# A change to a kernel

A Trainium2 kernel in Tile. Each change is traced through the code before it is run; then its result is given, and at the end why.

## The inputs

From the reference program:

~~~python
D_MODEL = 1024
BATCH = 1
SEQ = 256
DEPTH = 1
HEAD_DIM = 64
N_HEADS = 4
BRANCH_W = N_HEADS * HEAD_DIM
N_BRANCH = 4
Q_BLOCK = 128
CMP_BLOCK = 32
SEL_BLOCK = 64
SEL_TOPK = 16
NSA_WINDOW = 512
SWA_WINDOW = 128
SWA_KV_HEADS = 2
RET_CHUNK = 128
RMS_EPS = 1e-6
LN_EPS = 1e-5
NEG_INF = -1e30
TINY = 1e-30
FORCED_SCORE = 1e4
IN_WIDTHS = (
    BRANCH_W, 6 * HEAD_DIM, 3 * N_HEADS, BRANCH_W,
    BRANCH_W, SWA_KV_HEADS * HEAD_DIM, SWA_KV_HEADS * HEAD_DIM, BRANCH_W,
    BRANCH_W, BRANCH_W, BRANCH_W, BRANCH_W,
    BRANCH_W, BRANCH_W, BRANCH_W, BRANCH_W,
)
IN_W = sum(IN_WIDTHS)
IN_OFFSETS = tuple(int(v) for v in np.cumsum(IN_WIDTHS)[:-1])
DEPTH_2 = 2
N_A_LAYERS = DEPTH_2 // 2
N_B_LAYERS = DEPTH_2 - N_A_LAYERS
CONV_WIDTH = 31
DIFF_HEADS = 8
DIFF_HEAD_DIM = 64
DIFF_V_DIM = 2 * DIFF_HEAD_DIM
ROT_DIM = DIFF_HEAD_DIM // 4
ROPE_THETA = 500000.0
MEM_TOKENS = 256
MEM_HEADS = 4
MEM_HEAD_DIM = D_MODEL // MEM_HEADS
SUBLN_EPS = 1e-5
def setup_inputs(seed=0):
    out = dict(first_inputs(seed))
    for name, value in second_inputs(seed + 1).items():
        if name != "x":
            out[name + "_2"] = value
    return out
def setup_inputs(seed=0):
    import zlib
    import numpy as np
    out = dict(_drawn_inputs(seed))
    spreads = {}
    factors = {'b_ada': 3.063,
     'norm_g': 3.098,
     'cmp_pos': 8.0,
     'sink': 8.0,
     'norm_mix_2': 3.468,
     'norm_mem_2': 8.0,
     'norm_ffn_2': 3.117,
     'norm_final_2': 2.963,
     'conv_b_pw1_2': 5.93,
     'conv_ln_g_2': 2.907,
     'conv_ln_b_2': 5.5,
     'conv_b_pw2_2': 3.209,
     'kv_norm_2': 4.857,
     'diff_lambda_k1_2': 4.685,
     'diff_lambda_k2_2': 5.248,
     'diff_subln_g_2': 6.195}
    for name, (base, spread) in spreads.items():
        noise = np.random.default_rng([zlib.crc32(name.encode()), seed]).standard_normal(out[name].shape)
        drawn = base * np.exp(spread * noise) if base else spread * noise
        out[name] = jnp.asarray(drawn.astype(out[name].dtype))
    for name, factor in factors.items():
        out[name] = (out[name] * factor).astype(out[name].dtype)
    return out
~~~

## The kernel

This version passes the check below. Parts that the changes do not touch are left out, as marked.

~~~python
import math
from contextlib import ExitStack
import numpy as np
import concourse.bass as bass
import concourse.tile as tile
from concourse import mybir
F32 = mybir.dt.float32
F32R = mybir.dt.float32r
I32 = mybir.dt.int32
AF = mybir.ActivationFunctionType
ALU = mybir.AluOpType
AX = mybir.AxisListType
PSUM = bass.MemoryType.PSUM
P = 128
D = 1024
S = 256
HID = 2816
UW = 2048
TINY = 1e-30
NEG = -8e30
LAMBDA_INIT = 0.8 - 0.6 * math.exp(-0.3)
A_Q, A_KV, A_G, A_Z = 0, 256, 640, 652
B_Q, B_K, B_V, B_Z = 908, 1164, 1292, 1420
C_Q, C_K, C_V, C_Z = 1676, 1932, 2188, 2444
D_Q, D_K, D_V, D_Z = 2700, 2956, 3212, 3468
def _cols(*spans):
    return np.concatenate([np.arange(a, a + n) for a, n in spans])
# ... lines 28 to 42 left out
_START = "mm" + "am" * 12 + "mm"
def _units():
    u = []
    def fm(key, mat, n, cols=None):
        for j in range(0, n, 256):
            u.append((f"{key}{j // 256}", mat, cols, 0, 8, j, min(256, n - j)))
    def tm(key, mat, n, cols=None, nw=512):
        for j in range(0, n, nw):
            for k in range(2):
                u.append((f"{key}{j // nw}k{k}", mat, cols, 4 * k, 4, j, min(nw, n - j)))
# ... lines 53 to 64 left out
    todo = [(i, n) for i in range(4) for n in range(2)]
# ... lines 66 to 76 left out
    def mem_ffn(i):
        tm(f"mq{i}_", f"mem_w_q{i}", D)
        tm(f"mo{i}_", f"mem_w_o{i}", D)
        for j in range(HID // 256):
            u.append((f"fg{i}_{j}", f"ffn_w_gate{i}", None, 0, 8, 256 * j, 256))
            u.append((f"fu{i}_{j}", f"ffn_w_up{i}", None, 0, 8, 256 * j, 256))
            u.append((f"fd{i}_{j}", f"ffn_w_down{i}", None, 2 * j, 2, 0, D))
# ... lines 84 to 90 left out
UNITS = _units()
UIDX = {u[0]: i for i, u in enumerate(UNITS)}
_COLS = [("c", 8), ("b_ada", 24), ("norm_g", 8), ("b_pw1", 16), ("b_dw", 8), ("w_dw", 256),
# ... lines 94 to 96 left out
COFF, NCOL = {}, 0
# ... lines 98 to 100 left out
_ROWS = ["final_g", "norm_final", "b_pw2", "small"]
ROFF = {n: i for i, n in enumerate(_ROWS)}
_TABS = [("ident", 128), ("cau", 256), ("strict", 128), ("cmpb", 64), ("cmpm", 16), ("invf", 8), ("eye32", 32)]
TOFF, NTAB = {}, 0
# ... lines 105 to 107 left out
def _tables():
# ... lines 109 to 124 left out
    tab["eye32"] = 0.5 * np.tile(np.eye(32), (4, 1))
# ... lines 126 to 134 left out
def _fm(v):
    return np.asarray(v).reshape(-1, P).T
# ... lines 137 to 148 left out
    for i, (_, m, cols, k0, kc, n0, nw) in enumerate(UNITS):
# ... lines 150 to 180 left out
    tabs, bias, dec = _tables()
# ... lines 182 to 184 left out
def body(ctx, tc, a, out, dbg=None):
    nc = tc.nc
    dbg = dbg or {}
    V, A, T, SY = nc.vector, nc.scalar, nc.tensor, nc.sync
    cp = ctx.enter_context(tc.tile_pool(name="cp", bufs=1))
    ring = ctx.enter_context(tc.tile_pool(name="ring", bufs=1))
    acts = ctx.enter_context(tc.tile_pool(name="acts", bufs=1))
    sm = ctx.enter_context(tc.tile_pool(name="sm", bufs=3))
    pm = ctx.enter_context(tc.tile_pool(name="pm", bufs=4, space=PSUM))
    pa = ctx.enter_context(tc.tile_pool(name="pa", bufs=4, space=PSUM))
    dr = ctx.enter_context(tc.tile_pool(name="dr", bufs=1, space=bass.MemoryType.DRAM))
    uid = [0]
    def nm(s):
        uid[0] += 1
        return f"{s}_{uid[0]}"
    def tl(pool, tag, w, bufs=1, dt=F32):
        return pool.tile([P, w], dt, tag=tag, name=nm(tag), bufs=bufs)
    def smt(tag, w):
        return sm.tile([P, w], F32, tag=tag, name=nm(tag), bufs=3)
    def mmp():
        return pm.tile([P, 512], F32, tag="mm", name=nm("mm"))
    def atp():
        return pa.tile([P, 512], F32, tag="at", name=nm("at"))
    def dump(name, ap):
        if name in dbg:
            SY.dma_start(dbg[name], ap)
    tabs = cp.tile([P, NTAB], F32, name="tabs")
    cols = cp.tile([P, NCOL], F32, name="cols")
    srow = cp.tile([P, 320], F32, name="srow")
    x = cp.tile([P, 2, D], F32, name="x")
    def tab(n):
        return tabs[:, TOFF[n]:TOFF[n] + dict(_TABS)[n]]
    def col(n, i=0, w=1):
        return cols[:, COFF[n] + i:COFF[n] + i + w]
    ident = tab("ident")
    def bcrow(n):
        t = tl(sm, "bc", D, 2)
        SY.dma_start(t, a["rows"][ROFF[n]:ROFF[n] + 1, :].to_broadcast([P, D]))
        return t
    def raw_unit(key):
        i = UIDX[key]
        kc, nw = UNITS[i][4], UNITS[i][6]
        t = tl(ring, "raw", UW, 3)
        SY.dma_start(t[:, :kc * nw], a["w"][i, :, :kc * nw])
        return t, kc, nw
    def split_into(hi, lo, src):
        A.copy(hi, src)
        V.tensor_tensor(lo, src, hi.bitcast(F32), ALU.subtract)
    def unit(key):
        t, kc, nw = raw_unit(key)
        r = []
        step = D if kc == 8 or kc * nw == D else kc * nw // 2
        for s in range(0, kc * nw, step):
            hi, lo = tl(ring, "whi", D, 5, F32R), tl(ring, "wlo", D, 5, F32R)
            split_into(hi[:, :step], lo[:, :step], t[:, s:s + step])
            r.append(tuple(z[:, :step].rearrange("p (k n) -> p k n", n=P if kc == 8 else nw) for z in (hi, lo)))
        return r
    def fmv(t):
        return t.rearrange("p (b k t) -> p b k t", b=2, k=8)
    def new_act():
        return fmv(tl(acts, "act", UW, 4, F32R)), fmv(tl(acts, "act", UW, 4, F32R))
    def to_fm(o, act, w):
        (xh, xl), (wh, wl) = act, w
        for k in range(8):
            for i, (w_, x_) in enumerate(((wh, xh), (wh, xl), (wl, xh))):
                T.matmul(o, w_[:, k, :], x_[:, :, k, :], start=k == 0 and i == 0, stop=k == 7 and i == 2)
    def to_tm(o, act, b, ws, nsl=slice(None)):
        xh, xl = act
        tot = sum(w[0].shape[1] for w in ws)
        k = 0
        for wh, wl in ws:
            for kk in range(wh.shape[1]):
                for i, (x_, w_) in enumerate(((xh, wh), (xl, wh), (xh, wl))):
                    T.matmul(o, x_[:, b, k, :], w_[:, kk, nsl], start=k == 0 and i == 0, stop=k == tot - 1 and i == 2)
                k += 1
    def tm_phase(key, act, fin, nb=2):
        for n in range(nb):
            ws = unit(f"{key}{n}k0") + unit(f"{key}{n}k1")
            nw = ws[0][0].shape[2]
            for b in range(2):
                p = mmp()
                to_tm(p[:, :nw], act, b, ws)
                fin(b, n, p)
    MAGIC = 0x5F3759DF - (1 << 22) - (1 << 31)
    def rsqrt(hv, n):
        y = smt(f"rsy{n}", n)
        t = smt(f"rst{n}", n)
        V.tensor_scalar(t.bitcast(I32), hv.bitcast(I32), 1, None, ALU.logical_shift_right)
        V.tensor_scalar(y.bitcast(I32), t.bitcast(I32), -1, MAGIC, ALU.mult, ALU.add)
        for _ in range(3):
            V.tensor_tensor(t, y, y, ALU.mult)
            V.tensor_tensor(t, t, hv, ALU.mult)
            y2 = smt(f"rsy{n}", n)
            V.scalar_tensor_tensor(y2, t, 1.5, y, ALU.subtract, ALU.mult)
            y = y2
        return y
    def transposes(srcs):
        p = atp()
        for c, s in enumerate(srcs):
            T.transpose(p[:, c * P:(c + 1) * P], s, ident)
        return p[:, :len(srcs) * P]
    def k_t(p):
        return p.rearrange("p (k t) -> p k t", t=P)
    def chunks(src, c0, n=4):
        return [src[:, (c0 + c) * P:(c0 + c + 1) * P] for c in range(n)]
    def tm_to_act(act, b, src):
        for c0 in (0, 4):
            p = k_t(transposes(chunks(src, c0)))
            split_into(act[0][:, b, c0:c0 + 4, :], act[1][:, b, c0:c0 + 4, :], p)
    def x_acts(*gains):
        r = [new_act() for _ in gains]
        for n in range(2):
            for b in range(2):
                p = k_t(transposes(chunks(x[:, b, :], 4 * n)))
                for act, g in zip(r, gains):
                    f = tl(sm, "xs", 512, 3)
                    V.tensor_tensor(k_t(f), p, g[:, 4 * n:4 * n + 4, None].to_broadcast([P, 4, P]), ALU.mult)
                    split_into(act[0][:, b, 4 * n:4 * n + 4, :], act[1][:, b, 4 * n:4 * n + 4, :], k_t(f))
        return r
    def x_stat(b, eps=1e-6):
        ss, hv = smt("ss", 2), smt("hv", 1)
        for n in range(2):
            A.activation(tl(sm, "junk", 512, 1), x[:, b, n * 512:n * 512 + 512], AF.Square, accum_out=ss[:, n:n + 1])
        V.tensor_tensor(hv, ss[:, 0:1], ss[:, 1:2], ALU.add)
        V.tensor_scalar(hv, hv, 0.5 / D, 0.5 * eps, ALU.mult, ALU.add)
        return rsqrt(hv, 1)
    def over_partitions(r):
        t = tl(sm, "rbc", 256, 2)
        A.copy(t, transposes([z.to_broadcast([P, P]) for z in r]))
        return t
    def transposed(pool, pieces, bufs=3):
        r = []
        for s in range(0, len(pieces), 4):
            part = pieces[s:s + 4]
            p = transposes(part)
            t = tl(pool, "pt", 512, bufs)
            (A.copy if (s // 4) % 2 == 0 else V.tensor_copy)(t[:, :P * len(part)], p)
            r += chunks(t, 0, len(part))
        return r
    def fin_half(b, n, p, scale=0.5):
        nsl = slice(n * 512, n * 512 + 512)
        V.scalar_tensor_tensor(x[:, b, nsl], p, scale, x[:, b, nsl], ALU.mult, ALU.add)
    def fin_add(b, n, p):
        nsl = slice(n * 512, n * 512 + 512)
        V.tensor_tensor(x[:, b, nsl], p, x[:, b, nsl], ALU.add)
    FMAX = -3.0e38
    kvd = [[dr.tile([P, UW], F32, name=f"kvd{i}{j}") for j in range(2)] for i in range(2)]
    rope = cp.tile([P, 2, 2, 8], F32, name="rope")
    lam = cp.tile([P, 1], F32, name="lam")
    subg = cp.tile([P, 1], F32, name="subg")
    gq = cp.tile([P, 8], F32, name="gq")
    with tc.tile_pool(name="p0", bufs=1) as p0:
# ... lines 337 to 380 left out
        csil = p0.tile([P, 8, 32], F32, name="csil")
        V.tensor_copy(csil, ct[:, :, None].to_broadcast([P, 8, 32]))
        mod = cp.tile([P, 24], F32, name="mod")
# ... lines 384 to 412 left out
        gs = cp.tile([P, 8], F32, name="gs")
        V.scalar_tensor_tensor(gs, mod[:, 8:16], 1.0, col("norm_g", 0, 8), ALU.add, ALU.mult)
        hact = new_act()
# ... lines 416 to 424 left out
        posi = cp.tile([P, 2], I32, name="posi")
        SY.dma_start(posi, a["posn"])
        posf = cp.tile([P, 2], F32, name="posf")
# ... lines 428 to 431 left out
        BIGC = float(1.5 * 2 ** 23)
# ... lines 433 to 445 left out
        r1, r2 = smt("turns", 16), smt("turns", 16)
# ... lines 447 to 462 left out
    with tc.tile_pool(name="p1", bufs=1) as p1:
# ... lines 464 to 468 left out
        vt = p1.tile([P, 2, 512], F32, name="vt")
        dvt = p1.tile([P, 2, 268], F32, name="dvt")
        def fm_unit(key):
            p = mmp()
            for j, w in enumerate(unit(key + "0")):
                to_fm(p[:, j * 256:j * 256 + 256], hact, w)
            return p
# ... lines 476 to 498 left out
        cs = p1.tile([P, 4, 32], F32, name="cs")
# ... lines 500 to 505 left out
        kc = p1.tile([P, 8], F32, name="kc")
# ... lines 507 to 509 left out
        vcbd = p1.tile([P, 256], F32, name="vcbd")
# ... lines 511 to 518 left out
        def fin_z(i):
            def fin(b, n, p):
                z = p1.tile([P, 512], F32, name=nm("z"))
                zt = tl(p1, "t2", 512, 5)
                A.activation(zt, p, AF.Tanh, scale=0.5)
                V.scalar_tensor_tensor(z, zt, 1.0, p, ALU.add, ALU.mult)
                sz[i][b], sz[i + 1][b] = z[:, :256], z[:, 256:]
            return fin
        tm_phase("zab", hact, fin_z(0), 1)
        tm_phase("zcd", hact, fin_z(2), 1)
        tg = p1.tile([P, 2, 12], F32, name="tg")
        A.activation(tg, dvt[:, :, 256:268], AF.Tanh, scale=0.5)
        yh, yl = (tl(acts, "act", UW, 4, F32R).rearrange("p (i b k t) -> p i b k t", i=4, b=2, k=2) for _ in range(2))
        def finish_branch(i, b, o, sc):
            y = tl(p1, "y", 256, 2)
            V.scalar_tensor_tensor(y, o, sc, sz[i][b], ALU.mult, ALU.mult)
            dump(f"y{i}{b}", y)
            split_into(yh[:, i, b], yl[:, i, b], k_t(transposes(chunks(y, 0, 2))))
        def t2():
            return tl(p1, "t2", 512, 5)
        def half(i):
            return slice(64 * i, 64 * i + 64)
# ... lines 541 to 594 left out
        def scores(qn, kn, b, half_of, chunk_of, kchunk_of):
            nk = P * (b + 1)
            ps, n, r = [atp(), atp()], [0, 0], []
            for h in range(4):
                hf = half_of(h)
                o = ps[hf][:, n[hf] * 256:n[hf] * 256 + nk]
                n[hf] += 1
                T.matmul(o, qk[qn][half(hf), chunk_of(h), b * P:b * P + P], qk[kn][half(hf), kchunk_of(h), :nk])
                r.append(o)
            return r
        def weigh(b, av, col_of):
            todo = [(h, kb) for h in range(4) for kb in range(b + 1)]
            pts = transposed(p1, [av[h][:, kb * P:(kb + 1) * P] for h, kb in todo])
            o = atp()
            for (h, kb), pt in zip(todo, pts):
                c = col_of(h)
                T.matmul(o[:, half(h)], pt, vt[:, kb, c:c + 64], start=kb == 0, stop=kb == b)
            return o[:, :256]
        def h_d(t):
            return t.rearrange("p (h d) -> p h d", d=64)
        def swa(b):
# ... lines 616 to 698 left out
        swab = swat.rearrange("p (h k) -> p h k", h=4)
        def fm_pair(key, n0, c0, n1=None, c1=None):
            p = fm_unit(key)
            for n, c, j, cpy in ((n0, c0, 0, A.copy), (n1, c1, 1, V.tensor_copy)):
                if n:
                    if n not in qk:
                        qk[n] = f2()
                    cpy(qk[n][:, c, :], p[:, 256 * j:256 * j + 256])
# ... lines 707 to 717 left out
        mgd = tl(p1, "mgd", UW).rearrange("p (b n) -> p b n", b=2)
        tms = {}
        def merge_gate(i, n):
            ws = unit(f"mg{i}_{n}k0") + unit(f"mg{i}_{n}k1")
            tv = tms[i, n] = tl(p1, "tm", D, 3).rearrange("p (b n) -> p b n", b=2)
            for b in range(2):
                p = mmp()
                to_tm(p, hact, b, ws)
                A.activation(tv[:, b], p, AF.Tanh, scale=0.5)
        def project(i, n):
            w = unit(f"br{i}_{n}")
            nsl = slice(n * 512, n * 512 + 512)
            tv = tms.pop((i, n))
            for b in range(2):
                p = mmp()
                to_tm(p, (yh[:, i], yl[:, i]), b, w)
                if i == 0:
                    V.scalar_tensor_tensor(mgd[:, b, nsl], tv[:, b], 1.0, p, ALU.add, ALU.mult)
                else:
                    t = t2()
                    V.scalar_tensor_tensor(t, tv[:, b], 1.0, p, ALU.add, ALU.mult)
                    V.tensor_tensor(mgd[:, b, nsl], mgd[:, b, nsl], t, ALU.add)
        todo = [(i, n) for i in range(4) for n in range(2)]
        for k, (i, n) in enumerate(todo):
            merge_gate(i, n)
            if k > 1:
                project(*todo[k - 2])
        project(*todo[6])
        project(*todo[7])
        dump("mgd", mgd)
        gact = new_act()
        for b in range(2):
            tm_to_act(gact, b, mgd[:, b, :])
        gateb = tl(p1, "tm", D, 3)
        for c0 in (0, 4):
            A.copy(gateb[:, c0 * P:(c0 + 4) * P], transposes([gq[:, c0 + c:c0 + c + 1].to_broadcast([P, P]) for c in range(4)]))
        def fin_out(b, n, p):
            nsl = slice(n * 512, n * 512 + 512)
            t = t2()
            V.tensor_tensor(t, p, gateb[:, nsl], ALU.mult)
            V.tensor_tensor(x[:, b, nsl], x[:, b, nsl], t, ALU.add)
        tm_phase("wo", gact, fin_out)
    fgm = smt("fgm", 8)
    V.tensor_tensor(fgm, col("final_g", 0, 8), col("norm_mix0", 0, 8), ALU.mult)
    hact, = x_acts(fgm)
    fg, bp = bcrow("final_g"), bcrow("b_pw2")
    rr = []
    for b in range(2):
        r1 = x_stat(b)
        V.scalar_tensor_tensor(x[:, b, :], x[:, b, :], r1, fg, ALU.mult, ALU.mult)
        dump("x1", x)
        r = smt("r12", 1)
        V.tensor_tensor(r, r1, x_stat(b), ALU.mult)
        rr.append(r)
    rbc = over_partitions(rr)
    for b in range(2):
        V.tensor_tensor(x[:, b, :], x[:, b, :], bp, ALU.add)
    with tc.tile_pool(name="p2", bufs=1) as p2:
        bgh = p2.tile([P, 8], F32, name="bgh")
        V.tensor_scalar(bgh, col("b_pw1", 8, 8), 0.5, None, ALU.mult)
        u = p2.tile([P, 8, 288], F32, name="u")
        V.memset(u[:, :, 0:30], 0.0)
        V.memset(u[:, :, 286:288], 0.0)
        cacc = p2.tile([P, 8, 256], F32, name="cacc")
        eye32 = tab("eye32")[:, None, :].to_broadcast([P, 32, 32])
        for j in range(4):
# ... lines 784 to 796 left out
            rep = p2.tile([P, 4, 2, 284], F32, tag="rep", name=nm("rep"), bufs=2)
# ... lines 798 to 805 left out
            for jj in range(2):
                c = 2 * j + jj
                wd = p2.tile([P, 8, 4, 32], F32, tag="wd", name=nm("wd"), bufs=2)
# ... lines 809 to 820 left out
        sact = new_act()
        for b in range(2):
# ... lines 823 to 833 left out
            for c0 in (0, 4):
                p = transposes(chunks(v, c0))
                t, z = tl(p2, "lnt", 512, 2), tl(p2, "lnz", 512, 2)
                for i in range(4):
                    c, sl = c0 + i, slice(i * P, i * P + P)
                    A.activation(t[:, sl], p[:, sl], AF.Tanh, bias=lbh[:, c:c + 1], scale=lgh[:, c:c + 1])
                    V.tensor_scalar(z[:, sl], p[:, sl], col("ln_g", c), col("ln_b", c), ALU.mult, ALU.add)
                V.scalar_tensor_tensor(z, t, 1.0, z, ALU.add, ALU.mult)
                split_into(sact[0][:, b, c0:c0 + 4, :], sact[1][:, b, c0:c0 + 4, :], k_t(z))
        tm_phase("pwo", sact, fin_half)
    dump("x2", x)
    def mem_attention(i):
        with tc.tile_pool(name=f"pm{i}", bufs=1) as pp:
            kTt, vvt = tl(pp, "kT", UW), tl(pp, "vv", UW)
            SY.dma_start(kTt, kvd[i][0])
            SY.dma_start(vvt, kvd[i][1])
            kT = kTt.rearrange("p (c m) -> p c m", c=8)
            vv = vvt.rearrange("p (b n) -> p b n", b=2)
            hact, = x_acts(col(f"norm_mem{i}", 0, 8))
            r = [x_stat(b) for b in range(2)]
            qt = [tl(pp, "qt", D, 2) for _ in range(2)]
            tm_phase(f"mq{i}_", hact, lambda b, n, p: A.activation(qt[b][:, n * 512:n * 512 + 512], p, AF.Copy, scale=r[b]))
            oact = new_act()
            for b in range(2):
                qT = tl(pp, "qT", D, 2)
                for c0 in (0, 4):
                    V.tensor_copy(qT[:, c0 * P:c0 * P + 512], transposes(chunks(qt[b], c0)))
                e = tl(pp, "e", D, 2)
                nx, den, rd = smt("nx", 4), smt("den4", 4), smt("rd4", 4)
                for hp in range(2):
                    p = atp()
                    hs = slice(2 * hp, 2 * hp + 2)
                    for h in (2 * hp, 2 * hp + 1):
                        for c in range(2):
                            cc = 2 * h + c
                            T.matmul(p[:, (h % 2) * 256:(h % 2) * 256 + 256], qT[:, cc * P:cc * P + P], kT[:, cc, :],
                                     start=c == 0, stop=c == 1)
                    V.tensor_reduce(nx[:, hs], p.rearrange("p (h m) -> p h m", h=2), AX.X, ALU.max, negate=True)
                    V.tensor_scalar(nx[:, hs], nx[:, hs], 0.0625, None, ALU.mult)
                    for h in (2 * hp, 2 * hp + 1):
                        A.activation(e[:, h * 256:h * 256 + 256], p[:, (h % 2) * 256:(h % 2) * 256 + 256], AF.Exp,
                                     bias=nx[:, h:h + 1], scale=0.0625, accum_out=den[:, h:h + 1])
                    V.reciprocal(rd[:, hs], den[:, hs])
                    for h in (2 * hp, 2 * hp + 1):
                        V.tensor_scalar(e[:, h * 256:h * 256 + 256], e[:, h * 256:h * 256 + 256], rd[:, h:h + 1], None, ALU.mult)
                pts = transposed(pp, chunks(e, 0, 8))
                for g in range(2):
                    p = atp()
                    for c in range(4):
                        cc = 4 * g + c
                        for kb in range(2):
                            T.matmul(p[:, c * P:c * P + P], vv[:, kb, cc * P:cc * P + P], pts[2 * (cc // 2) + kb],
                                     start=kb == 0, stop=kb == 1)
                    split_into(oact[0][:, b, 4 * g:4 * g + 4, :], oact[1][:, b, 4 * g:4 * g + 4, :], k_t(p))
            tm_phase(f"mo{i}_", oact, fin_add)
    def ffn(i):
        with tc.tile_pool(name=f"pf{i}", bufs=1) as pp:
            hact, = x_acts(col(f"norm_ffn{i}", 0, 8))
            r = [x_stat(b) for b in range(2)]
            rbc = over_partitions(r)
            rh = []
            for b in range(2):
                rh.append(smt("rh", 1))
                V.tensor_scalar(rh[b], r[b], 0.5, None, ALU.mult)
            acc = [[mmp(), mmp()] for _ in range(2)]
            nj = HID // 256
            def down(j, ud, hh, hl):
                for jj in range(2):
                    wh, wl = ud[jj]
                    for b in range(2):
                        bs = slice(b * P, b * P + P)
                        for n in range(2):
                            nsl = slice(n * 512, n * 512 + 512)
                            for q, (h_, w_) in enumerate(((hh, wh), (hl, wh), (hh, wl))):
                                T.matmul(acc[b][n], h_[:, jj, bs], w_[:, 0, nsl], start=j + jj + q == 0,
                                         stop=j == nj - 1 and jj == 1 and q == 2)
            prev = None
            for j in range(nj):
                ug, uu = unit(f"fg{i}_{j}"), unit(f"fu{i}_{j}")
                hh, hl = (tl(pp, n, 512, 2, F32R).rearrange("p (c t) -> p c t", c=2) for n in ("hidh", "hidl"))
                for jj in range(2):
                    p = atp()
                    to_fm(p[:, 0:256], hact, ug[jj])
                    to_fm(p[:, 256:512], hact, uu[jj])
                    t, f = tl(pp, "ft", 256, 2), tl(pp, "ff", 256, 2)
                    V.tensor_tensor(f, p[:, 0:256], rbc, ALU.mult)
                    A.activation(t, f, AF.Tanh, scale=0.5)
                    V.scalar_tensor_tensor(f, t, 1.0, f, ALU.add, ALU.mult)
                    V.tensor_tensor(f, f, p[:, 256:512], ALU.mult)
                    split_into(hh[:, jj, :], hl[:, jj, :], f)
                if prev is not None:
                    down(*prev)
                prev = (j, unit(f"fd{i}_{j}"), hh, hl)
            down(*prev)
            for b in range(2):
                for n in range(2):
                    fin_half(b, n, acc[b][n], rh[b])
    def rotate(pool, t, b):
        tv = t.rearrange("p (g d) -> p g d", g=8)
        a1, a2 = tv[:, :, 0:8], tv[:, :, 8:16]
        cs_ = rope[:, 0, b, None, :].to_broadcast([P, 8, 8])
        sn_ = rope[:, 1, b, None, :].to_broadcast([P, 8, 8])
        w = [tl(pool, f"ro{k}", 64, 2).rearrange("p (g d) -> p g d", g=8) for k in range(4)]
        V.tensor_tensor(w[0], a1, cs_, ALU.mult)
        V.tensor_tensor(w[1], a2, sn_, ALU.mult)
        V.tensor_tensor(w[2], a1, sn_, ALU.mult)
        V.tensor_tensor(w[3], a2, cs_, ALU.mult)
        V.tensor_tensor(a1, w[0], w[1], ALU.subtract)
        V.tensor_tensor(a2, w[2], w[3], ALU.add)
    def diff_attention():
        with tc.tile_pool(name="pd", bufs=1) as pp:
            kact, qact = x_acts(col("kv_norm", 0, 8), col("norm_mix1", 0, 8))
            r = [x_stat(b) for b in range(2)]
            kT = tl(pp, "kT", UW).rearrange("p (h t) -> p h t", h=8)
            qT = tl(pp, "qT", UW).rearrange("p (h t) -> p h t", h=8)
            vs = tl(pp, "vs", UW).rearrange("p (b n) -> p b n", b=2)
            def side(dst, key, act):
                def fin(b, n, p):
                    t = tl(pp, "qt", 512, 4)
                    A.activation(t, p, AF.Copy, scale=r[b])
                    rotate(pp, t, b)
                    A.copy(dst[:, 4 * n:4 * n + 4, b * P:b * P + P], k_t(transposes(chunks(t, 0))))
                tm_phase(key, act, fin)
            side(kT, "dk", kact)
            side(qT, "dqs", qact)
            dens = [[smt(f"{n}{b}", 16) for n in ("den16", "rd16", "lr16")] for b in range(2)]
            def weights_of(b, h2):
                nk = P * (b + 1)
                den, rd, lr = dens[b]
                denv, rdv = (z.rearrange("p (h c) -> p h c", c=2) for z in (den, rd))
                ps = [atp(), atp()]
                m, nx = smt("m4", 4), smt("nx", 4)
                for hh in range(2):
                    h = 2 * h2 + hh
                    for c in range(2):
                        sl = slice(64 * c, 64 * c + 64)
                        T.matmul(ps[c][:, hh * 256:hh * 256 + nk], qT[sl, h, b * P:b * P + P], kT[sl, h, :nk])
                ev = tl(pp, "e", D, 4).rearrange("p (h c k) -> p h c k", h=2, c=2)[:, :, :, :nk]
                for hh in range(2):
                    for c in range(2):
                        i_ = 2 * hh + c
                        V.tensor_tensor_reduce(out=ev[:, hh, c], in0=ps[c][:, hh * 256:hh * 256 + nk],
                                               in1=tab("cau")[:, 256 - nk:], scale=1.0, scalar=FMAX, op0=ALU.add,
                                               op1=ALU.max, accum_out=m[:, i_:i_ + 1])
                V.tensor_scalar(nx, m, -0.125, None, ALU.mult)
                for hh in range(2):
                    for c in range(2):
                        i_ = 2 * hh + c
                        A.activation(ev[:, hh, c], ev[:, hh, c], AF.Exp, bias=nx[:, i_:i_ + 1], scale=0.125,
                                     accum_out=den[:, 4 * h2 + i_:4 * h2 + i_ + 1])
                V.reciprocal(rd[:, 4 * h2:4 * h2 + 4], den[:, 4 * h2:4 * h2 + 4])
                hs = slice(2 * h2, 2 * h2 + 2)
                V.tensor_tensor(lr[:, hs], denv[:, hs, 0], rdv[:, hs, 1], ALU.mult)
                V.tensor_scalar(lr[:, hs], lr[:, hs], lam, -1.0, ALU.mult, ALU.mult)
                for hh in range(2):
                    V.scalar_tensor_tensor(ev[:, hh, 0], ev[:, hh, 1], lr[:, 2 * h2 + hh:2 * h2 + hh + 1], ev[:, hh, 0],
                                           ALU.mult, ALU.add)
                todo = [(hh, kb) for hh in range(2) for kb in range(b + 1)]
                return zip(todo, transposed(pp, [ev[:, hh, 0, kb * P:kb * P + P] for hh, kb in todo], 6))
            pend = [weights_of(0, h2) for h2 in range(4)]
            tm_phase("dvs", kact, lambda b, n, p: A.activation(vs[:, b, n * 512:n * 512 + 512], p, AF.Copy, scale=r[b]))
            oact = new_act()
            for b in (0, 1):
                rdv = dens[b][1].rearrange("p (h c) -> p h c", c=2)
                o = [mmp(), mmp()]
                for h2 in range(4):
                    for (hh, kb), pt in pend[h2] if b == 0 else weights_of(b, h2):
                        h = 2 * h2 + hh
                        T.matmul(o[h // 4][:, (h % 4) * P:(h % 4) * P + P], pt, vs[:, kb, h * P:h * P + P],
                                 start=kb == 0, stop=kb == b)
                ot, ss, sq = tl(pp, "ot", D, 2), smt("ss8", 8), tl(pp, "e", D, 4)
                otv = ot.rearrange("p (h d) -> p h d", h=8)
                for g in range(2):
                    V.tensor_tensor(otv[:, 4 * g:4 * g + 4], o[g].rearrange("p (h d) -> p h d", h=4),
                                    rdv[:, 4 * g:4 * g + 4, 0:1].to_broadcast([P, 4, P]), ALU.mult)
                A.activation(sq, ot, AF.Square)
                V.tensor_reduce(ss, sq.rearrange("p (h d) -> p h d", h=8), AX.X, ALU.add)
                V.tensor_scalar(ss, ss, 0.5 / P, 0.5e-5, ALU.mult, ALU.add)
                rr = rsqrt(ss, 8)
                V.tensor_tensor(otv, otv, rr[:, :, None].to_broadcast([P, 8, P]), ALU.mult)
                for c0 in (0, 4):
                    pv = k_t(transposes(chunks(ot, c0)))
                    hi = oact[0][:, b, c0:c0 + 4, :]
                    A.activation(hi, pv, AF.Copy, scale=subg)
                    V.scalar_tensor_tensor(oact[1][:, b, c0:c0 + 4, :], pv, subg, hi.bitcast(F32), ALU.mult, ALU.subtract)
            tm_phase("dos", oact, fin_add)
    mem_attention(0)
    dump("x3", x)
    ffn(0)
    dump("x4", x)
    diff_attention()
    dump("x5", x)
    mem_attention(1)
    dump("x6", x)
    ffn(1)
    nf = bcrow("norm_final")
    ov = out.rearrange("o (b p) n -> p (o b) n", b=2)
    for b in range(2):
        r = x_stat(b)
        for n in range(2):
            nsl = slice(n * 512, n * 512 + 512)
            y = tl(sm, "xs", 512, 3)
            V.scalar_tensor_tensor(y, x[:, b, nsl], r, nf[:, nsl], ALU.mult, ALU.mult)
            SY.dma_start(ov[:, b, nsl], y)
def build(arrays, dbg=None):
    import concourse.bacc as bacc
    nc = bacc.Bacc("TRN2", target_bir_lowering=False, num_devices=1)
    a = {k: nc.dram_tensor(f"in_{k}", v.shape, mybir.dt.from_np(v.dtype), kind="ExternalInput").ap() for k, v in arrays.items()}
    out = nc.dram_tensor("out_0_dram", (1, S, D), F32, kind="ExternalOutput").ap()
    d = None
    if dbg:
        d = {k: nc.dram_tensor("dbg_" + k, s, F32, kind="ExternalOutput").ap() for k, s in dbg.items() if k != "stop"}
        d["stop"] = dbg.get("stop")
    with tile.TileContext(nc) as tc, ExitStack() as ctx:
        body(ctx, tc, a, out, d)
    return nc
def kernel(**inputs):
    from concourse.bass_utils import run_bass_kernel_spmd
    arrays = _arrays(inputs)
    nc = build(arrays)
    r = run_bass_kernel_spmd(nc, [{f"in_{k}": v for k, v in arrays.items()}], core_ids=[0])
    return r.results[0]["out_0_dram"]
~~~

## The check

Each version is built for the chip and then run in the instruction-level simulator with its race detector on. The run must end, and the outputs must be finite and agree with the reference within bounds. A version can fail by a data race, a semaphore race, a deadlock, NaN or inf, wrong values, a read of memory that it has not written, or a refusal by the build. The simulator fills memory that was never written with NaN and refuses most reads of bytes that still belong to an earlier tile. Tile gives a tile its slot at its first write; tiles of one tag take their slots in the order in which the code first writes them, while other ready work may be reordered; a deadlock over slots is found when the kernel is built.

## Change 1, to the kernel above

~~~diff
--- before.py
+++ after.py
@@ -199,8 +199,8 @@
         return f"{s}_{uid[0]}"
     def tl(pool, tag, w, bufs=1, dt=F32):
         return pool.tile([P, w], dt, tag=tag, name=nm(tag), bufs=bufs)
-    def smt(tag, w):
-        return sm.tile([P, w], F32, tag=tag, name=nm(tag), bufs=3)
+    def smt(tag, w, bufs=3):
+        return sm.tile([P, w], F32, tag=tag, name=nm(tag), bufs=bufs)
     def mmp():
         return pm.tile([P, 512], F32, tag="mm", name=nm("mm"))
     def atp():
@@ -271,10 +271,13 @@
         t = smt(f"rst{n}", n)
         V.tensor_scalar(t.bitcast(I32), hv.bitcast(I32), 1, None, ALU.logical_shift_right)
         V.tensor_scalar(y.bitcast(I32), t.bitcast(I32), -1, MAGIC, ALU.mult, ALU.add)
-        for _ in range(3):
-            V.tensor_tensor(t, y, y, ALU.mult)
-            V.tensor_tensor(t, t, hv, ALU.mult)
-            y2 = smt(f"rsy{n}", n)
+        for i in range(3):
+            if n == 1:
+                V.scalar_tensor_tensor(t, y, hv, y, ALU.mult, ALU.mult)
+            else:
+                V.tensor_tensor(t, y, y, ALU.mult)
+                V.tensor_tensor(t, t, hv, ALU.mult)
+            y2 = smt(f"rsy{n}", n) if i < 2 else smt(f"rsr{n}", n, 6)
             V.scalar_tensor_tensor(y2, t, 1.5, y, ALU.subtract, ALU.mult)
             y = y2
         return y
@@ -287,27 +290,35 @@
         return p.rearrange("p (k t) -> p k t", t=P)
     def chunks(src, c0, n=4):
         return [src[:, (c0 + c) * P:(c0 + c + 1) * P] for c in range(n)]
-    def tm_to_act(act, b, src):
-        for c0 in (0, 4):
-            p = k_t(transposes(chunks(src, c0)))
-            split_into(act[0][:, b, c0:c0 + 4, :], act[1][:, b, c0:c0 + 4, :], p)
-    def x_acts(*gains):
-        r = [new_act() for _ in gains]
-        for n in range(2):
-            for b in range(2):
-                p = k_t(transposes(chunks(x[:, b, :], 4 * n)))
-                for act, g in zip(r, gains):
-                    f = tl(sm, "xs", 512, 3)
-                    V.tensor_tensor(k_t(f), p, g[:, 4 * n:4 * n + 4, None].to_broadcast([P, 4, P]), ALU.mult)
-                    split_into(act[0][:, b, 4 * n:4 * n + 4, :], act[1][:, b, 4 * n:4 * n + 4, :], k_t(f))
-        return r
-    def x_stat(b, eps=1e-6):
-        ss, hv = smt("ss", 2), smt("hv", 1)
-        for n in range(2):
-            A.activation(tl(sm, "junk", 512, 1), x[:, b, n * 512:n * 512 + 512], AF.Square, accum_out=ss[:, n:n + 1])
-        V.tensor_tensor(hv, ss[:, 0:1], ss[:, 1:2], ALU.add)
-        V.tensor_scalar(hv, hv, 0.5 / D, 0.5 * eps, ALU.mult, ALU.add)
-        return rsqrt(hv, 1)
+    class Prep:
+        def __init__(self, *gains):
+            self.gains, self.acts, self.hv, self.r = gains, None, {}, [None, None]
+        def part(self, b, n, stat=True):
+            if self.acts is None:
+                self.acts = [new_act() for _ in self.gains]
+            xb = x[:, b, n * 512:n * 512 + 512]
+            p = transposes(chunks(xb, 0))
+            for (hi, lo), g in zip(self.acts, self.gains):
+                for i in range(4):
+                    c, sl = 4 * n + i, slice(i * P, i * P + P)
+                    A.activation(hi[:, b, c, :], p[:, sl], AF.Copy, scale=g[:, c:c + 1])
+                    V.scalar_tensor_tensor(lo[:, b, c, :], p[:, sl], g[:, c:c + 1], hi[:, b, c, :].bitcast(F32), ALU.mult, ALU.subtract)
+            if stat:
+                self.stat(b, n)
+        def stat(self, b, n, eps=1e-6):
+            ss, hv = smt("ss", 1), smt("hv", 1)
+            A.activation(tl(sm, "junk", 512, 1), x[:, b, n * 512:n * 512 + 512], AF.Square, accum_out=ss)
+            if n == 0:
+                V.tensor_scalar(hv, ss, 0.5 / D, 0.5 * eps, ALU.mult, ALU.add)
+                self.hv[b] = hv
+            else:
+                V.scalar_tensor_tensor(hv, ss, 0.5 / D, self.hv[b], ALU.mult, ALU.add)
+                self.r[b] = rsqrt(hv, 1)
+    def x_stat(b):
+        q = Prep()
+        q.stat(b, 0)
+        q.stat(b, 1)
+        return q.r[b]
     def over_partitions(r):
         t = tl(sm, "rbc", 256, 2)
         A.copy(t, transposes([z.to_broadcast([P, P]) for z in r]))
@@ -321,12 +332,13 @@
             (A.copy if (s // 4) % 2 == 0 else V.tensor_copy)(t[:, :P * len(part)], p)
             r += chunks(t, 0, len(part))
         return r
-    def fin_half(b, n, p, scale=0.5):
-        nsl = slice(n * 512, n * 512 + 512)
-        V.scalar_tensor_tensor(x[:, b, nsl], p, scale, x[:, b, nsl], ALU.mult, ALU.add)
-    def fin_add(b, n, p):
-        nsl = slice(n * 512, n * 512 + 512)
-        V.tensor_tensor(x[:, b, nsl], p, x[:, b, nsl], ALU.add)
+    def fin_x(nxt, scale=0.5):
+        def fin(b, n, p):
+            nsl = slice(n * 512, n * 512 + 512)
+            V.scalar_tensor_tensor(x[:, b, nsl], p, scale if isinstance(scale, float) else scale[b], x[:, b, nsl], ALU.mult, ALU.add)
+            if nxt is not None:
+                nxt.part(b, n)
+        return fin
     FMAX = -3.0e38
     kvd = [[dr.tile([P, UW], F32, name=f"kvd{i}{j}") for j in range(2)] for i in range(2)]
     rope = cp.tile([P, 2, 2, 8], F32, name="rope")
@@ -742,12 +754,18 @@
             merge_gate(i, n)
             if k > 1:
                 project(*todo[k - 2])
+        gact = [None]
+        def merged(n):
+            if gact[0] is None:
+                gact[0] = new_act()
+            for b in range(2):
+                p = k_t(transposes(chunks(mgd[:, b, :], 4 * n)))
+                split_into(gact[0][0][:, b, 4 * n:4 * n + 4, :], gact[0][1][:, b, 4 * n:4 * n + 4, :], p)
         project(*todo[6])
+        merged(0)
         project(*todo[7])
+        merged(1)
         dump("mgd", mgd)
-        gact = new_act()
-        for b in range(2):
-            tm_to_act(gact, b, mgd[:, b, :])
         gateb = tl(p1, "tm", D, 3)
         for c0 in (0, 4):
             A.copy(gateb[:, c0 * P:(c0 + 4) * P], transposes([gq[:, c0 + c:c0 + c + 1].to_broadcast([P, P]) for c in range(4)]))
@@ -756,14 +774,16 @@
             t = t2()
             V.tensor_tensor(t, p, gateb[:, nsl], ALU.mult)
             V.tensor_tensor(x[:, b, nsl], x[:, b, nsl], t, ALU.add)
-        tm_phase("wo", gact, fin_out)
-    fgm = smt("fgm", 8)
-    V.tensor_tensor(fgm, col("final_g", 0, 8), col("norm_mix0", 0, 8), ALU.mult)
-    hact, = x_acts(fgm)
+            nxt.part(b, n)
+        fgm = cp.tile([P, 8], F32, name="fgm")
+        V.tensor_tensor(fgm, col("final_g", 0, 8), col("norm_mix0", 0, 8), ALU.mult)
+        nxt = Prep(fgm)
+        tm_phase("wo", gact[0], fin_out)
+    hact = nxt.acts[0]
     fg, bp = bcrow("final_g"), bcrow("b_pw2")
     rr = []
     for b in range(2):
-        r1 = x_stat(b)
+        r1 = nxt.r[b]
         V.scalar_tensor_tensor(x[:, b, :], x[:, b, :], r1, fg, ALU.mult, ALU.mult)
         dump("x1", x)
         r = smt("r12", 1)
@@ -840,56 +860,53 @@
                     V.tensor_scalar(z[:, sl], p[:, sl], col("ln_g", c), col("ln_b", c), ALU.mult, ALU.add)
                 V.scalar_tensor_tensor(z, t, 1.0, z, ALU.add, ALU.mult)
                 split_into(sact[0][:, b, c0:c0 + 4, :], sact[1][:, b, c0:c0 + 4, :], k_t(z))
-        tm_phase("pwo", sact, fin_half)
+        nxt = Prep(col("norm_mem0", 0, 8))
+        tm_phase("pwo", sact, fin_x(nxt))
     dump("x2", x)
-    def mem_attention(i):
+    def mem_attention(i, prep):
         with tc.tile_pool(name=f"pm{i}", bufs=1) as pp:
             kTt, vvt = tl(pp, "kT", UW), tl(pp, "vv", UW)
             SY.dma_start(kTt, kvd[i][0])
             SY.dma_start(vvt, kvd[i][1])
             kT = kTt.rearrange("p (c m) -> p c m", c=8)
             vv = vvt.rearrange("p (b n) -> p b n", b=2)
-            hact, = x_acts(col(f"norm_mem{i}", 0, 8))
-            r = [x_stat(b) for b in range(2)]
-            qt = [tl(pp, "qt", D, 2) for _ in range(2)]
-            tm_phase(f"mq{i}_", hact, lambda b, n, p: A.activation(qt[b][:, n * 512:n * 512 + 512], p, AF.Copy, scale=r[b]))
-            oact = new_act()
-            for b in range(2):
-                qT = tl(pp, "qT", D, 2)
-                for c0 in (0, 4):
-                    V.tensor_copy(qT[:, c0 * P:c0 * P + 512], transposes(chunks(qt[b], c0)))
-                e = tl(pp, "e", D, 2)
-                nx, den, rd = smt("nx", 4), smt("den4", 4), smt("rd4", 4)
-                for hp in range(2):
-                    p = atp()
-                    hs = slice(2 * hp, 2 * hp + 2)
-                    for h in (2 * hp, 2 * hp + 1):
-                        for c in range(2):
-                            cc = 2 * h + c
-                            T.matmul(p[:, (h % 2) * 256:(h % 2) * 256 + 256], qT[:, cc * P:cc * P + P], kT[:, cc, :],
-                                     start=c == 0, stop=c == 1)
-                    V.tensor_reduce(nx[:, hs], p.rearrange("p (h m) -> p h m", h=2), AX.X, ALU.max, negate=True)
-                    V.tensor_scalar(nx[:, hs], nx[:, hs], 0.0625, None, ALU.mult)
-                    for h in (2 * hp, 2 * hp + 1):
-                        A.activation(e[:, h * 256:h * 256 + 256], p[:, (h % 2) * 256:(h % 2) * 256 + 256], AF.Exp,
-                                     bias=nx[:, h:h + 1], scale=0.0625, accum_out=den[:, h:h + 1])
-                    V.reciprocal(rd[:, hs], den[:, hs])
-                    for h in (2 * hp, 2 * hp + 1):
-                        V.tensor_scalar(e[:, h * 256:h * 256 + 256], e[:, h * 256:h * 256 + 256], rd[:, h:h + 1], None, ALU.mult)
-                pts = transposed(pp, chunks(e, 0, 8))
-                for g in range(2):
-                    p = atp()
-                    for c in range(4):
-                        cc = 4 * g + c
-                        for kb in range(2):
-                            T.matmul(p[:, c * P:c * P + P], vv[:, kb, cc * P:cc * P + P], pts[2 * (cc // 2) + kb],
-                                     start=kb == 0, stop=kb == 1)
-                    split_into(oact[0][:, b, 4 * g:4 * g + 4, :], oact[1][:, b, 4 * g:4 * g + 4, :], k_t(p))
-            tm_phase(f"mo{i}_", oact, fin_add)
-    def ffn(i):
+            hact, r = prep.acts[0], prep.r
+            oact = []
+            def heads(b, n, pq):
+                if not oact:
+                    oact.append(new_act())
+                qt, qT, e = tl(pp, "qt", 512, 3), tl(pp, "qT", 512, 3), tl(pp, "e", 512, 3)
+                A.activation(qt, pq, AF.Copy, scale=r[b])
+                V.tensor_copy(qT, transposes(chunks(qt, 0)))
+                nx, den, rd = smt("nx", 2), smt("den2", 2), smt("rd2", 2)
+                p = atp()
+                for h in range(2):
+                    for c in range(2):
+                        cc = 2 * h + c
+                        T.matmul(p[:, h * 256:h * 256 + 256], qT[:, cc * P:cc * P + P], kT[:, 4 * n + cc, :], start=c == 0, stop=c == 1)
+                V.tensor_reduce(nx, p.rearrange("p (h m) -> p h m", h=2), AX.X, ALU.max, negate=True)
+                V.tensor_scalar(nx, nx, 0.0625, None, ALU.mult)
+                for h in range(2):
+                    hs = slice(h * 256, h * 256 + 256)
+                    A.activation(e[:, hs], p[:, hs], AF.Exp, bias=nx[:, h:h + 1], scale=0.0625, accum_out=den[:, h:h + 1])
+                V.reciprocal(rd, den)
+                for h in range(2):
+                    hs = slice(h * 256, h * 256 + 256)
+                    V.tensor_scalar(e[:, hs], e[:, hs], rd[:, h:h + 1], None, ALU.mult)
+                pts = transposed(pp, chunks(e, 0))
+                p = atp()
+                for c in range(4):
+                    cc = 4 * n + c
+                    for kb in range(2):
+                        T.matmul(p[:, c * P:c * P + P], vv[:, kb, cc * P:cc * P + P], pts[2 * (c // 2) + kb], start=kb == 0, stop=kb == 1)
+                split_into(oact[0][0][:, b, 4 * n:4 * n + 4, :], oact[0][1][:, b, 4 * n:4 * n + 4, :], k_t(p))
+            tm_phase(f"mq{i}_", hact, heads)
+            nxt = Prep(col(f"norm_ffn{i}", 0, 8))
+            tm_phase(f"mo{i}_", oact[0], fin_x(nxt, 1.0))
+        return nxt
+    def ffn(i, prep, nxt):
         with tc.tile_pool(name=f"pf{i}", bufs=1) as pp:
-            hact, = x_acts(col(f"norm_ffn{i}", 0, 8))
-            r = [x_stat(b) for b in range(2)]
+            hact, r = prep.acts[0], prep.r
             rbc = over_partitions(r)
             rh = []
             for b in range(2):
@@ -898,10 +915,10 @@
             acc = [[mmp(), mmp()] for _ in range(2)]
             nj = HID // 256
             def down(j, ud, hh, hl):
-                for jj in range(2):
-                    wh, wl = ud[jj]
-                    for b in range(2):
-                        bs = slice(b * P, b * P + P)
+                for b in range(2):
+                    bs = slice(b * P, b * P + P)
+                    for jj in range(2):
+                        wh, wl = ud[jj]
                         for n in range(2):
                             nsl = slice(n * 512, n * 512 + 512)
                             for q, (h_, w_) in enumerate(((hh, wh), (hl, wh), (hh, wl))):
@@ -927,7 +944,7 @@
             down(*prev)
             for b in range(2):
                 for n in range(2):
-                    fin_half(b, n, acc[b][n], rh[b])
+                    fin_x(nxt, rh)(b, n, acc[b][n])
     def rotate(pool, t, b):
         tv = t.rearrange("p (g d) -> p g d", g=8)
         a1, a2 = tv[:, :, 0:8], tv[:, :, 8:16]
@@ -940,22 +957,24 @@
         V.tensor_tensor(w[3], a2, cs_, ALU.mult)
         V.tensor_tensor(a1, w[0], w[1], ALU.subtract)
         V.tensor_tensor(a2, w[2], w[3], ALU.add)
-    def diff_attention():
+    def diff_attention(prep, nxt):
         with tc.tile_pool(name="pd", bufs=1) as pp:
-            kact, qact = x_acts(col("kv_norm", 0, 8), col("norm_mix1", 0, 8))
-            r = [x_stat(b) for b in range(2)]
+            (kact, qact), r = prep.acts, prep.r
             kT = tl(pp, "kT", UW).rearrange("p (h t) -> p h t", h=8)
             qT = tl(pp, "qT", UW).rearrange("p (h t) -> p h t", h=8)
             vs = tl(pp, "vs", UW).rearrange("p (b n) -> p b n", b=2)
-            def side(dst, key, act):
+            def side(dst, key, act, then):
                 def fin(b, n, p):
                     t = tl(pp, "qt", 512, 4)
                     A.activation(t, p, AF.Copy, scale=r[b])
                     rotate(pp, t, b)
                     A.copy(dst[:, 4 * n:4 * n + 4, b * P:b * P + P], k_t(transposes(chunks(t, 0))))
+                    if then is not None:
+                        for h2 in (2 * n, 2 * n + 1):
+                            pend[b, h2] = then(b, h2)
                 tm_phase(key, act, fin)
-            side(kT, "dk", kact)
-            side(qT, "dqs", qact)
+            pend = {}
+            side(kT, "dk", kact, None)
             dens = [[smt(f"{n}{b}", 16) for n in ("den16", "rd16", "lr16")] for b in range(2)]
             def weights_of(b, h2):
                 nk = P * (b + 1)
@@ -968,7 +987,7 @@
                     for c in range(2):
                         sl = slice(64 * c, 64 * c + 64)
                         T.matmul(ps[c][:, hh * 256:hh * 256 + nk], qT[sl, h, b * P:b * P + P], kT[sl, h, :nk])
-                ev = tl(pp, "e", D, 4).rearrange("p (h c k) -> p h c k", h=2, c=2)[:, :, :, :nk]
+                ev = tl(pp, "e", D, 3).rearrange("p (h c k) -> p h c k", h=2, c=2)[:, :, :, :nk]
                 for hh in range(2):
                     for c in range(2):
                         i_ = 2 * hh + c
@@ -989,43 +1008,50 @@
                     V.scalar_tensor_tensor(ev[:, hh, 0], ev[:, hh, 1], lr[:, 2 * h2 + hh:2 * h2 + hh + 1], ev[:, hh, 0],
                                            ALU.mult, ALU.add)
                 todo = [(hh, kb) for hh in range(2) for kb in range(b + 1)]
-                return zip(todo, transposed(pp, [ev[:, hh, 0, kb * P:kb * P + P] for hh, kb in todo], 6))
-            pend = [weights_of(0, h2) for h2 in range(4)]
-            tm_phase("dvs", kact, lambda b, n, p: A.activation(vs[:, b, n * 512:n * 512 + 512], p, AF.Copy, scale=r[b]))
-            oact = new_act()
-            for b in (0, 1):
-                rdv = dens[b][1].rearrange("p (h c) -> p h c", c=2)
-                o = [mmp(), mmp()]
-                for h2 in range(4):
-                    for (hh, kb), pt in pend[h2] if b == 0 else weights_of(b, h2):
+                return list(zip(todo, transposed(pp, [ev[:, hh, 0, kb * P:kb * P + P] for hh, kb in todo], 8)))
+            side(qT, "dqs", qact, weights_of)
+            oact = []
+            def outputs(b, g):
+                if not oact:
+                    oact.append(new_act())
+                o = mmp()
+                for h2 in (2 * g, 2 * g + 1):
+                    for (hh, kb), pt in pend[b, h2]:
                         h = 2 * h2 + hh
-                        T.matmul(o[h // 4][:, (h % 4) * P:(h % 4) * P + P], pt, vs[:, kb, h * P:h * P + P],
-                                 start=kb == 0, stop=kb == b)
-                ot, ss, sq = tl(pp, "ot", D, 2), smt("ss8", 8), tl(pp, "e", D, 4)
-                otv = ot.rearrange("p (h d) -> p h d", h=8)
-                for g in range(2):
-                    V.tensor_tensor(otv[:, 4 * g:4 * g + 4], o[g].rearrange("p (h d) -> p h d", h=4),
-                                    rdv[:, 4 * g:4 * g + 4, 0:1].to_broadcast([P, 4, P]), ALU.mult)
-                A.activation(sq, ot, AF.Square)
-                V.tensor_reduce(ss, sq.rearrange("p (h d) -> p h d", h=8), AX.X, ALU.add)
-                V.tensor_scalar(ss, ss, 0.5 / P, 0.5e-5, ALU.mult, ALU.add)
-                rr = rsqrt(ss, 8)
-                V.tensor_tensor(otv, otv, rr[:, :, None].to_broadcast([P, 8, P]), ALU.mult)
-                for c0 in (0, 4):
-                    pv = k_t(transposes(chunks(ot, c0)))
-                    hi = oact[0][:, b, c0:c0 + 4, :]
-                    A.activation(hi, pv, AF.Copy, scale=subg)
-                    V.scalar_tensor_tensor(oact[1][:, b, c0:c0 + 4, :], pv, subg, hi.bitcast(F32), ALU.mult, ALU.subtract)
-            tm_phase("dos", oact, fin_add)
-    mem_attention(0)
+                        T.matmul(o[:, (h % 4) * P:(h % 4) * P + P], pt, vs[:, kb, h * P:h * P + P], start=kb == 0, stop=kb == b)
+                hs = slice(4 * g, 4 * g + 4)
+                rd = dens[b][1].rearrange("p (h c) -> p h c", c=2)[:, hs, 0]
+                h_d = lambda t: t.rearrange("p (h d) -> p h d", h=4)
+                ss, rq, ot, sq = smt("ss4", 4), smt("rq", 4), tl(pp, "qt", 512, 4), tl(pp, "qt", 512, 4)
+                A.activation(sq, o, AF.Square)
+                V.tensor_tensor(rq, rd, rd, ALU.mult)
+                V.tensor_scalar(rq, rq, 0.5 / P, None, ALU.mult)
+                V.tensor_reduce(ss, h_d(sq), AX.X, ALU.add)
+                V.tensor_tensor(ss, ss, rq, ALU.mult)
+                V.tensor_scalar(ss, ss, 0.5e-5, None, ALU.add)
+                rr, sc = rsqrt(ss, 4), smt("sc4", 4)
+                V.tensor_tensor(sc, rr, rd, ALU.mult)
+                V.tensor_tensor(h_d(ot), h_d(o), sc[:, :, None].to_broadcast([P, 4, P]), ALU.mult)
+                pv = k_t(transposes(chunks(ot, 0)))
+                hi = oact[0][0][:, b, hs, :]
+                A.activation(hi, pv, AF.Copy, scale=subg)
+                V.scalar_tensor_tensor(oact[0][1][:, b, hs, :], pv, subg, hi.bitcast(F32), ALU.mult, ALU.subtract)
+            def fin_v(b, n, p):
+                A.activation(vs[:, b, n * 512:n * 512 + 512], p, AF.Copy, scale=r[b])
+                outputs(b, n)
+            tm_phase("dvs", kact, fin_v)
+            tm_phase("dos", oact[0], fin_x(nxt, 1.0))
+    nxt = mem_attention(0, nxt)
     dump("x3", x)
-    ffn(0)
+    dprep = Prep(col("kv_norm", 0, 8), col("norm_mix1", 0, 8))
+    ffn(0, nxt, dprep)
     dump("x4", x)
-    diff_attention()
+    nxt = Prep(col("norm_mem1", 0, 8))
+    diff_attention(dprep, nxt)
     dump("x5", x)
-    mem_attention(1)
+    nxt = mem_attention(1, nxt)
     dump("x6", x)
-    ffn(1)
+    ffn(1, nxt, None)
     nf = bcrow("norm_final")
     ov = out.rearrange("o (b p) n -> p (o b) n", b=2)
     for b in range(2):
~~~

### Trace

1. The diff, hunk by hunk:
- `smt` gains a `bufs` argument.
- `rsqrt` uses one `scalar_tensor_tensor` when n is 1, and puts its last value in tag `rsr{n}` with 6 slots.
- `tm_to_act` and `x_acts` go. `Prep` fills an act pair and the row statistics per half (b, n). `x_stat` becomes a wrapper.
- `fin_x` replaces `fin_half` and `fin_add`, and calls `nxt.part`.
- The merge uses `merged(0)` before `project(*todo[7])`. `fin_out` calls `nxt.part`. `fgm` moves to `cp`.
- `mem_attention` works per half in `heads`. Tags `qt`, `qT`, `e` become 512 wide with 3 slots.
- `down` puts b outside jj.
- `diff_attention` computes all weights during `dqs` (`pt` with 8 slots) and outputs during `dvs`.

2. `rsqrt`. The new `V.scalar_tensor_tensor(t, y, hv, y, ALU.mult, ALU.mult)` gives (y·hv)·y, the old product in another order. `hv` is a [P, 1] pointer scalar, legal on VectorE. MAGIC contains −2^31, so y starts negative. Each `(t - 1.5) * y` flips the sign, and three flips end positive. The `i < 2` test moves only the third result to `rsr`. Tag `rsy1` now has three tiles per call in three slots.

3. Can `rsr1` run out of its 6 slots? After `wo`, two are live, then two from `x_stat` join until `r12` is formed. Later at most the two of a consumer and two of the next `Prep` overlap: in `mo`, `r` of the query side is already spent; in `dos`, likewise. Four or fewer are held.

4. `Prep.stat`. For n = 0, `hv = ss*0.5/D + 0.5*eps`. For n = 1, `hv = ss*0.5/D + self.hv[b]`. Together this is half the mean square plus half eps, as before. `tm_phase` visits (b,n) as (0,0), (1,0), (0,1), (1,1): four `hv` tiles over 3 slots. The fourth needs the first, whose last read formed the third. In `ffn` the order is (0,0), (0,1), (1,0), (1,1), which keeps n = 0 first for each b.

5. `Prep.part`. It transposes `x[:, b, n*512:...]`, just updated by the caller. hi gets `p*g` by ACT with `scale=g[:, c:c+1]`; lo gets `p*g - hi` on VectorE from PSUM and SBUF. One PSUM input only, as the Trainium skill's PSUM page requires. ACT and VectorE read the same bank, but the framework orders same-bank pairs of two engines. Chunk c = 4n+i writes all of k = 0..7 over both n. The values equal x times gain.

6. `act` slots: four, two per pair. During the merge, hact and yh/yl fill all four. `merged(0)` writes gact before `project(3,1)`; who yields? `todo` index 7 has run `merge_gate(3,1)` inside the loop, the last read of hact, so gact takes that pair. Reads of `mgd[:, b, 0:512]` follow `project(3,0)`, the last write of that half. `Prep(fgm)` in `wo` takes yh/yl, last read in `project(3,1)`. sact then takes gact's pair, and the `pwo` `Prep` takes the conv input's pair.

7. `act` slots in attention. In `mq`, hact and oact make four; in `mo`, oact plus nxt, since hact is dead. At the end of `ffn(0)`, `dprep` needs two pairs: the dead oact pair and the gate/up input, last read by `to_fm` of j = 10. In `dvs`, kact is still read while `outputs(0,0)` writes oact. Must oact take kact's slot, which would block? Slots come from a free pool, and qact died with `dqs`, so qact's pair serves; kact stays until n = 1. In `dos`, nxt takes kact's.

8. `fin_out` names `nxt`, bound later in `body`. The call happens in `tm_phase("wo", ...)`, after `nxt = Prep(fgm)`, and `fgm` is written just above. `x` is then scaled in place only after the transposes traced on it. `r1 = nxt.r[b]` is the same statistic as before.

9. `heads`, n = 1, h = 1, c = 1: cc = 3, `kT[:, 7, :]`, which is head 3, second chunk. `qT` chunk 3 is column 896 of the old query. `pts[2*(c//2)+kb]` picks e chunk 2h+kb. Output chunk cc = 4n+c is correct. Each start/stop pair closes before the next `start` in the bank, so the cleared bits touch no open group. `r[b]` was filled by the preceding phase. `den`, `nx`, `rd` are written in both columns before being read.

10. `down`. For each `acc[b][n]` the order is still jj = 0 then 1, q = 0, 1, 2. `start` holds at j = jj = q = 0, first in each bank; `stop` at j = 10, jj = 1, q = 2. Both fd tiles now live to about the end of the call. Weights: fd's 2 plus ug and uu's 4 exceed the 5 slots by one. The sixth tile, `uu[1]`, needs `ug[0]`, released by the jj = 0 matmuls, which need only `ug[0]` and `uu[0]`. No cycle forms, and fd of the new j is traced after `down`.

11. `fin_x(nxt, rh)`: `rh` is a list, so `scale[b]` is a [P, 1] tile; 0.5 and 1.0 are floats. `p` is an mm bank and the transposes use `at`, so four held `acc` banks do not block `part`.

12. `diff_attention`. `dk` finishes kT before `dqs`. `fin(b, n)` writes qT heads 4n..4n+3, and `weights_of` for h2 = 2n, 2n+1 reads exactly those. Each call makes one `pt` tile (2 or 4 pieces): 8 calls, 8 slots, all held until `dvs`. `e` has 3 slots and each is done at its transposes. `dens` columns 4·h2.. are written before use.

13. `outputs(1, 0)` reads `vs[:, 0..1, 0:512]`: `fin_v(0,0)` and `fin_v(1,0)` wrote them. The normalisation: sum(o²)·rd²·0.5/P + 0.5e-5 equals the old half mean of (o·rd)² plus eps, and `sc = rr*rd` restores o·rd·rr. `qt` tiles `sq` and `ot` fit 4 slots. `rsqrt(ss, 4)` takes the two-step branch. The list made by `list(zip(...))` is read once.

14. Space: `pd` drops `ot` (8 KiB) and one `e` (4 KiB), and adds two `pt` (4 KiB). The `pm` tags `qt`, `qT` and `e` shrink from 8 to 6 KiB each. `sm` grows by some small tiles. Lines left out might name a removed helper; that is not guessed at.

15. Forecast: no fault followed from any step. The riskiest new access is the write of oact during `dvs` while kact is still read; it is closed by qact's last read lying in `side(qT, "dqs", qact, weights_of)`. The version is expected to pass.

Verdict before the run: it passes the check (chance of passing: 88 in 100).

### Result

The version passed the check.

## Why change 1 passed

A near version deadlocked:

~~~text
DeadlockException: Deadlock detected!
Tile wd_763_4117 (needed by I-4118, InstTensorTensor from kernel.py::829) is waiting for a slot of tag 'wd' of pool 'p2' (bufs=2); all of that tag's slots are held by wd_745_3901, wd_746_3936.
Tile rsy1_712_3704 (needed by I-3705, InstTensorScalarPtr from kernel.py::281) is waiting for a slot of tag 'rsy1' of pool 'sm' (bufs=3); all of that tag's slots are held by rsy1_689_3621, rsy1_700_3680, rsy1_710_3699.
Tile mm_775_4207 (needed by I-4208, InstMatmult from kernel.py::250) is waiting for a slot of tag 'mm' of pool 'pm' (bufs=4); all of that tag's slots are held by mm_739_3775, mm_741_3829, mm_757_3991, mm_759_4045.
[cut]
~~~

From that version to this one:

~~~diff
--- before.py
+++ after.py
@@ -200,6 +200,6 @@
     def tl(pool, tag, w, bufs=1, dt=F32):
         return pool.tile([P, w], dt, tag=tag, name=nm(tag), bufs=bufs)
-    def smt(tag, w):
-        return sm.tile([P, w], F32, tag=tag, name=nm(tag), bufs=3)
+    def smt(tag, w, bufs=3):
+        return sm.tile([P, w], F32, tag=tag, name=nm(tag), bufs=bufs)
     def mmp():
         return pm.tile([P, 512], F32, tag="mm", name=nm("mm"))
@@ -272,5 +272,5 @@
         V.tensor_scalar(t.bitcast(I32), hv.bitcast(I32), 1, None, ALU.logical_shift_right)
         V.tensor_scalar(y.bitcast(I32), t.bitcast(I32), -1, MAGIC, ALU.mult, ALU.add)
-        for _ in range(3):
+        for i in range(3):
             if n == 1:
                 V.scalar_tensor_tensor(t, y, hv, y, ALU.mult, ALU.mult)
@@ -278,5 +278,5 @@
                 V.tensor_tensor(t, y, y, ALU.mult)
                 V.tensor_tensor(t, t, hv, ALU.mult)
-            y2 = smt(f"rsy{n}", n)
+            y2 = smt(f"rsy{n}", n) if i < 2 else smt(f"rsr{n}", n, 6)
             V.scalar_tensor_tensor(y2, t, 1.5, y, ALU.subtract, ALU.mult)
             y = y2
~~~

The riskiest point is how long the row statistics live. `Prep.stat` now forms both `nxt.r[0]` and `nxt.r[1]` during `wo`, before the loop that runs `r1 = nxt.r[b]` and then `x_stat(b)`. The old loop formed one `r1` at a time, so tag `rsy1` with 3 slots had room for it plus the two values that each `y2` step needs.

In the near version every `y2` used `rsy1`. Counting the names in code order, `rsy1_689` is `nxt.r[0]`, `rsy1_700` is `nxt.r[1]` and `rsy1_710` is the first `y` of `x_stat(0)`. `rsy1_712`, its first `y2`, then has no slot. `rsy1_710` is freed only once `rsy1_712` is written. `nxt.r[0]` waits for `V.tensor_tensor(r, r1, x_stat(b), ALU.mult)`, which needs that same `x_stat`; `nxt.r[1]` waits for the second trip. The loop closes. The `wd` and `mm` waits are likely downstream; the message is cut.

The passing line is `smt(f"rsy{n}", n) if i < 2 else smt(f"rsr{n}", n, 6)`. Results that outlive the call leave the scratch tag, and their own tag has 6 slots against at most four held. The rule, that a tile waits while all slots of its tag are held, comes from the message.

The trace in hindsight. The forecast was right. Step 3 decided it, with step 2's count of three `rsy1` tiles per call: results in `rsr1` hold at most four of 6 slots, and no held result blocks the `rsy1` scratch. The trace did not spell out the deadlock that would follow if the results stayed in `rsy1`. The pass bears out the arguments of steps 6, 7, 10 and 12 about `act`, `whi` and `pt` slots for the build and simulator, and the space sum of step 14, which named the growth of `sm` without a figure and could not count the lines left out. On a chip: not run.

To carry over. When a change computes a helper's results earlier so that several stay live while the helper runs again, count the slots of the tag they share with the helper's scratch values. Here two held results plus two scratch values exceed 3 slots.
